# A change to a kernel

A Trainium2 kernel in Tile for eight cores. Each change is traced through the code before it is run; then its result is given, and at the end why.

## The inputs

From the reference program:

~~~python
D_MODEL = 1024
BATCH = 1
SEQ = 1024
DEPTH = 2
CHUNK = 64
N_MIXERS = 2
N_MLSTM = (DEPTH + 1) // 2
N_DIFF = DEPTH // 2
M_HEADS = 4
M_DK = D_MODEL // M_HEADS
M_DV = D_MODEL // M_HEADS
M_CONV = 4
M_IN_COLS = 2 * M_HEADS * M_DK + 2 * M_HEADS * M_DV + 2 * M_HEADS
D_HEADS = 8
D_HD = D_MODEL // (2 * D_HEADS)
D_VD = 2 * D_HD
D_IN_COLS = 3 * D_HEADS * D_VD
Q_BLOCK = 128
REL_BUCKETS = 32
REL_MAX_DIST = 128
D_FF = 2816
FFN_CONV = 3
LN_EPS = 1e-5
DEEPNORM_ALPHA = (2.0 * DEPTH) ** 0.25
DEEPNORM_BETA = (8.0 * DEPTH) ** -0.25
kernel_name = "hybrid_mlstm_diffattn_convffn_trunk"
_drawn_inputs = setup_float32
def setup_float32(seed: int = 0) -> dict:
    key = jax.random.key(0)
    ks = jax.random.split(key, 24)
    f32 = jnp.float32
    nrm = lambda k, shape, s: jax.random.normal(k, shape, f32) * s
    D = D_MODEL
    b_i = nrm(ks[7], (N_MLSTM, M_HEADS), 0.1)
    b_f = jnp.linspace(3.0, 6.0, M_HEADS, dtype=f32)[None, :] + nrm(ks[8], (N_MLSTM, M_HEADS), 0.1)
    return {
        "x": nrm(ks[0], (BATCH, SEQ, D), 1.0),
        "c": nrm(ks[1], (BATCH, D), 1.0),
        "w_ada": nrm(ks[2], (DEPTH, D, 6 * D), 0.1 * D ** -0.5),
        "b_ada": nrm(ks[3], (DEPTH, 6 * D), 0.02),
        "ln_g": 1.0 + nrm(ks[4], (DEPTH, 2, D), 0.02),
        "ln_b": nrm(ks[5], (DEPTH, 2, D), 0.02),
        "m_w_in": nrm(ks[6], (N_MLSTM, D, M_IN_COLS), D ** -0.5),
        "m_b_gate": jnp.concatenate([b_i, b_f], axis=-1),
        "m_conv_w": nrm(ks[9], (N_MLSTM, M_CONV, 2 * M_HEADS * M_DK), M_CONV ** -0.5),
        "m_conv_b": nrm(ks[10], (N_MLSTM, 2 * M_HEADS * M_DK), 0.02),
        "m_norm_g": 1.0 + nrm(ks[11], (N_MLSTM, M_HEADS * M_DV), 0.02),
        "m_w_out": nrm(ks[12], (N_MLSTM, M_HEADS * M_DV, D), DEEPNORM_BETA * (M_HEADS * M_DV) ** -0.5),
        "d_w_in": nrm(ks[13], (N_DIFF, D, D_IN_COLS), D ** -0.5),
        "d_lambda": nrm(ks[14], (N_DIFF, 4, D_HD), 0.1),
        "d_norm_g": 1.0 + nrm(ks[15], (N_DIFF, D_HEADS * D_VD), 0.02),
        "d_w_out": nrm(ks[16], (N_DIFF, D_HEADS * D_VD, D), DEEPNORM_BETA * (D_HEADS * D_VD) ** -0.5),
        "rel_bias": nrm(ks[17], (REL_BUCKETS, D_HEADS), 0.3),
        "f_w_up": nrm(ks[18], (DEPTH, D, 2 * D_FF), D ** -0.5),
        "f_conv_w": nrm(ks[19], (DEPTH, FFN_CONV, 2 * D_FF), FFN_CONV ** -0.5),
        "f_conv_b": nrm(ks[20], (DEPTH, 2 * D_FF), 0.02),
        "f_w_down": nrm(ks[21], (DEPTH, D_FF, D), DEEPNORM_BETA * D_FF ** -0.5),
    }
def setup_float32(seed=0):
    import zlib
    import numpy as np
    out = dict(_drawn_inputs(seed))
    spreads = {}
    factors = {'m_conv_b': 8.0, 'm_norm_g': 8.0, 'd_norm_g': 8.0, 'f_conv_b': 5.935}
    for name, (base, spread) in spreads.items():
        noise = np.random.default_rng([zlib.crc32(name.encode()), seed]).standard_normal(out[name].shape)
        drawn = base * np.exp(spread * noise) if base else spread * noise
        out[name] = __import__('jax').numpy.asarray(drawn.astype(out[name].dtype))
    for name, factor in factors.items():
        out[name] = (out[name] * factor).astype(out[name].dtype)
    return out
def setup_inputs():
    return {k: jnp.asarray(v).astype(jnp.bfloat16) for k, v in setup_float32(0).items()}
~~~

## The kernel

This version passes the check below. Parts that the changes do not touch are left out, as marked.

~~~python
import itertools
import math
from contextlib import ExitStack
import numpy as np
import concourse.bass as bass
from concourse import mybir
BF = mybir.dt.bfloat16
F32 = mybir.dt.float32
I32 = mybir.dt.int32
ACT = mybir.ActivationFunctionType
OP = mybir.AluOpType
AXX = mybir.AxisListType.X
ALPHA = 4.0 ** 0.25
LINIT = 0.8 - 0.6 * math.exp(-0.3)
EPS = 1e-5
NEG = -1e30
G8 = [list(range(8))]
D = 1024
FF = 2816
FB = ((0, 128), (128, 128), (256, 96))
def input_shard_spec():
    return {}
def _bucket(rel):
    n = -rel
    ret = 16 if n < 0 else 0
    n = abs(n)
    if n < 8:
        return ret + n
    big = 8
    for j, edge in enumerate((12, 16, 23, 32, 46, 64, 91)):
        if n >= edge:
            big = 9 + j
    return ret + big
def _onehots():
    oh = np.zeros((32, 383), np.float32)
    for i in range(383):
        oh[_bucket(i - 255), i] += 1.0
    oh[15] -= 1.0
    return oh
def _trineg():
    tri = np.where(np.arange(128)[:, None] > np.arange(128)[None, :], NEG, 0.0)
    mk = np.zeros((2, 128, 2, 128), np.float32)
    mk[0, :, 0], mk[0, :, 1], mk[1, :, 1] = tri, NEG, tri
    return mk
def run(*gens):
    for g in gens:
        for _ in g:
            pass
def kernel(tc, ins, outs):
    nc = tc.nc
    out = outs[0]
    SP, PE, DVE, SC, PL = nc.sync, nc.tensor, nc.vector, nc.scalar, nc.gpsimd
# ... lines 53 to 55 left out
    rpar = (pid // 2) % 2
    order = {mybir.EngineType.PE, mybir.EngineType.Pool, mybir.EngineType.SP}
    with ExitStack() as es:
        cst = es.enter_context(tc.tile_pool(name="cst", bufs=1))
        wk = es.enter_context(tc.tile_pool(name="wk", bufs=2))
        rg = es.enter_context(tc.tile_pool(name="rg", bufs=1))
        pp = es.enter_context(tc.tile_pool(name="pp", bufs=1, space=bass.MemoryType.PSUM))
        dr = es.enter_context(tc.tile_pool(name="dr", bufs=1, space=bass.MemoryType.DRAM))
        guard = [tc.manual_schedule(engines=order)]
        guard[0].__enter__()
        def in_order(*more):
            guard[0].__exit__(None, None, None)
            guard[0] = tc.manual_schedule(engines=order | set(more))
            guard[0].__enter__()
        es.callback(lambda: guard[0].__exit__(None, None, None))
        def mm(w=512, dt=F32):
            return pp.tile([128, w], dt, name="mm", tag="mm", bufs=5)
        def tpt():
            return pp.tile([128, 4, 128], BF, name="tp", tag="tp", bufs=3)
        def smt(shape):
            return pp.tile(shape, F32, name="sm", tag="tp", bufs=3)
        def f512(shape=(128, 512)):
            return wk.tile(list(shape), F32, name="f", tag="f", bufs=6)
        def at(off, shape, dt, name):
            return rg.tile(shape, dt, name=name, offset=off)
        oh_d = nc.inline_tensor(_onehots().astype(mybir.dt.np(BF)), name="relonehot")
        id_d = nc.inline_tensor(np.eye(128, dtype=np.float32), name="ident")
        pm = np.zeros((128, 128), np.float32)
# ... lines 84 to 91 left out
        idb = cst.tile([128, 128], BF, name="idb")
        idf = cst.tile([128, 128], F32, name="idf")
        pmean = cst.tile([128, 128], F32, name="pmean")
        mk = cst.tile([128, 2, 128], F32, name="mk")
        self_ = cst.tile([1, 2, 128], F32, name="self")
        selb = cst.tile([1, 2, 128], BF, name="selb")
        selc = cst.tile([128, 2], F32, name="selc")
# ... lines 99 to 105 left out
        cT = cst.tile([128, 8], BF, name="cT")
        bA = cst.tile([128, 2], BF, name="bA")
        w0 = ins["m_w_in"][0]
        def wcols(start, n):
            return w0[:, bass.ds(start, n)].rearrange("(k p) n -> p k n", p=128)
        SP.dma_start(out=cT[:], in_=ins["c"][0, :].rearrange("(k p) -> p k", p=128))
        SC.dma_start(out=idf[:], in_=id_d[:])
        SP.dma_start(out=wa1[:], in_=ins["w_ada"][0][:, bass.ds(pid * 256, 256)].rearrange("(k p) n -> p k n", p=128))
# ... lines 114 to 124 left out
        bg = cst.tile([128, 2, 1], BF, name="bg")
        SP.dma_start(out=bg[:], in_=ins["m_b_gate"][0].rearrange("(g h) -> g h", h=4)[:, bass.ds(head, 1)].partition_broadcast(128))
        SP.dma_start(out=wkT[:], in_=wcols(1024 + head * 256, 256))
        DVE.memset(pM[:], 0.0)
        SP.dma_start(out=pM[0:8, :], in_=ins["m_conv_w"][0].rearrange("j (s f) -> j s f", s=2)[:, :, bass.ds(head * 256, 256)])
        cbr = at(48128, [1, 2, 256], BF, "cbr")
        SP.dma_start(out=cbr[:], in_=ins["m_conv_b"].rearrange("o (s f) -> o s f", s=2)[:, :, bass.ds(head * 256, 256)])
        SP.dma_start(out=pM[10:11, :], in_=ins["m_norm_g"][0:1, bass.ds(head * 256, 256)])
        SP.dma_start(out=pM[11:12, 0:128], in_=ins["d_norm_g"][0:1, bass.ds(pid * 128, 128)])
        SP.dma_start(out=wqT[:], in_=wcols(head * 256, 256))
        SP.dma_start(out=selc[:], in_=selc_d[bass.ds(half, 1)].rearrange("o p j -> (o p) j"))
        SP.dma_start(out=mk[:], in_=mk_d[bass.ds(half, 1)].rearrange("o p j n -> (o p) j n"))
        for tb in range(4, 8):
            SP.dma_start(out=xt[tb][:], in_=ins["x"][0, tb * 128:(tb + 1) * 128, :])
        SP.dma_start(out=wo[:], in_=wcols(3072 + head * 256, 256))
        SP.dma_start(out=pA[0:4, :], in_=ins["b_ada"][0, bass.ds(pid * 512 + 2048, 512)].rearrange("(k p) -> k p", p=128))
        SP.dma_start(out=pA[4:10, :], in_=ins["b_ada"][1, bass.ds(pid * 768, 768)].rearrange("(k p) -> k p", p=128))
        SP.dma_start(out=pC[0:32, :], in_=ins["ln_g"].rearrange("l j (k p) -> (l j k) p", p=128))
        SP.dma_start(out=pC[32:64, :], in_=ins["ln_b"].rearrange("l j (k p) -> (l j k) p", p=128))
        wa2 = at(20480, [128, 8, 512], BF, "wa2")
        wa3 = at(28672, [128, 8, 768], BF, "wa3")
        SP.dma_start(out=wa2[:], in_=ins["w_ada"][0][:, bass.ds(pid * 512 + 2048, 512)].rearrange("(k p) n -> p k n", p=128))
        SP.dma_start(out=wa3[:], in_=ins["w_ada"][1][:, bass.ds(pid * 768, 768)].rearrange("(k p) n -> p k n", p=128))
        SP.dma_start(out=pmean[:], in_=pm_d[:])
        SP.dma_start(out=pF[0:12, :], in_=ins["f_conv_w"].rearrange("l j (s f) -> (l j) s f", s=2)[:, :, bass.ds(pid * 352, 352)])
        SP.dma_start(out=pF[12:16, :], in_=ins["f_conv_b"].rearrange("l (s f) -> (l s) f", s=2)[:, bass.ds(pid * 352, 352)])
        xres = []
        for X in range(2):
            t = cst.tile([128, 512], BF, name=f"xres{X}")
            for hf in range(2):
                SP.dma_start(out=t[hf * 64:hf * 64 + 64, :], in_=ins["x"][0, bass.ds(pid * 64 + X * 512, 64), hf * 512:hf * 512 + 512])
            xres.append(t)
        wout = [None, None]
        wup = [None, None]
        wdn = [None, None]
        def load_wout(l):
            wout[l] = cst.tile([128, 8, D], BF, name="wout", tag="wout")
            w = ins["m_w_out" if l == 0 else "d_w_out"][0].rearrange("(k p) n -> p k n", p=128)
            for q in range(4):
                SP.dma_start(out=wout[l][:, 2 * q:2 * q + 2, :], in_=w[:, 2 * q:2 * q + 2, :])
        def load_wup(l):
            wup[l] = cst.tile([128, 8, 704], BF, name="wup", tag="wup")
            for s in range(2):
                SP.dma_start(out=wup[l][:, :, s * 352:s * 352 + 352], in_=ins["f_w_up"][l][:, bass.ds(pid * 352 + s * FF, 352)].rearrange("(k p) n -> p k n", p=128))
        def load_wdn(l):
            wdn[l] = [at(6144 * R, [128, 3, D], BF, f"wdn{l}{R}") for R in range(8)]
            for R in range(8):
                for dst, src in (
                    (wdn[l][R][:, 0:2, :], ins["f_w_down"][l, R * 352:R * 352 + 256, :].rearrange("(b p) n -> p b n", p=128)),
                    (wdn[l][R][0:96, 2, :], ins["f_w_down"][l, R * 352 + 256:R * 352 + 352, :]),
                ):
                    d = SP.dma_start(out=dst, in_=src)
                    tc.add_manual_dep(d.ins, last[0].name, mybir.DependencyInfo(mybir.DependencyClass.Sync, mybir.DependencyReason.DATA), reason="paced load")
                yield
        def load_ln(l, j):
            r = []
            for nm in ("ln_g", "ln_b"):
                t = cst.tile([128, 512], BF, name=nm, tag=nm, bufs=2)
                for hf in range(2):
                    SP.dma_start(out=t[hf * 64:hf * 64 + 64, :], in_=ins[nm][l, j, hf * 512:hf * 512 + 512].partition_broadcast(64))
                r.append(t)
            return r
        load_wout(0)
        load_wup(0)
        lnp0 = load_ln(0, 0)
        lnp1 = load_ln(0, 1)
        last = [None]
        tab = cst.tile([32, 1], BF, name="tab")
        SP.dma_start(out=tab[:], in_=ins["rel_bias"][:, bass.ds(pid, 1)])
        ohb = cst.tile([32, 383], BF, name="ohb")
        SP.dma_start(out=ohb[:], in_=oh_d[:])
        dl = cst.tile([128, 4, 64], BF, name="dl")
        SP.dma_start(out=dl[:], in_=ins["d_lambda"][0].partition_broadcast(128))
        DVE.tensor_copy(idb[:], idf[:])
        ln64 = cst.tile([128, 1], F32, name="ln64")
        PL.memset(ln64[:], math.log(64.0))
        one = cst.tile([1, 1], F32, name="one")
        PL.memset(one[:], 1.0)
        epsc = cst.tile([128, 2], F32, name="epsc")
        PL.memset(epsc[:], 0.0)
        PL.memset(epsc[:, 1:2], EPS)
        uT0 = at(75808, [128, 8, 1027], BF, "uT0")
        PL.memset(uT0[:, :, 0:3], 0.0)
        adaA = cst.tile([128, 16], F32, name="adaA")
        adaB = cst.tile([128, 8, 10], F32, name="adaB")
        state = {}
        def open_coll(outs_, n):
            state["g"] = tc.collective(replica_groups=G8, shared_outs=[t[:] for t in outs_], sems=n)
            state["cc"] = state["g"].__enter__()
            state["sems"] = list(state["cc"].sems)
        def close_coll():
            state["g"].__exit__(None, None, None)
        def send(dst, src, **pat):
            sm = state["sems"].pop(0)
            n = state["cc"].remote_dma_broadcast_einops(dst, src, remote_sem=sm, **pat)
            state["cc"].wait_inc(sm, n, acquire=[dst])
        open_coll([adaA, adaB], 2)
        pAs = cst.tile([128, 10], F32, name="pAs")
        th = cst.tile([128, 8], F32, name="cth")
        SC.activation(th[:], cT[:], ACT.Tanh, scale=0.5)
        cs = cst.tile([128, 8], BF, name="cs")
        DVE.scalar_tensor_tensor(th[:], th[:], 1.0, cT[:], OP.add, OP.mult)
        DVE.tensor_scalar(cs[:], th[:], 0.5, None, OP.mult)
        def ada_cols(w, nblk, dst, bias):
            p = smt([128, 16])
            for j in range(nblk):
                for k in range(8):
                    PE.matmul(p[:, j:j + 1], lhsT=w[:, k, j * 128:(j + 1) * 128], rhs=cs[:, k:k + 1], start=k == 0, stop=k == 7)
            return DVE.tensor_tensor(dst, p[:, 0:nblk], bias, OP.add)
        adaA_own = cst.tile([128, 2], F32, name="adaA_own")
        own = ada_cols(wa1, 2, adaA_own[:], bA[:])
        tc.add_manual_dep(first_w.ins, own.ins.name, mybir.DependencyInfo(mybir.DependencyClass.Sync, mybir.DependencyReason.DATA), reason="the small exchange goes first")
        send(adaA[:], adaA_own[:], repeat="R p j -> S p (R j)")
        s0 = cst.tile([128, 8], F32, name="s0")
        DVE.tensor_scalar(s0[:], adaA[:, 8:16], 1.0, None, OP.add)
        uq = [at(92256 + 4192 * X, [128, 8, 2, 131], BF, f"uq{X}") for X in range(2)]
        def xT(X):
            for k in range(8):
# ... lines 243 to 246 left out
                if k % 2:
                    SC.activation(o, p[:], ACT.Identity, bias=adaA[:, k:k + 1], scale=s0[:, k:k + 1])
                else:
                    DVE.tensor_scalar(o, p[:], s0[:, k:k + 1], adaA[:, k:k + 1], OP.mult, OP.add)
                yield
# ... lines 252 to 254 left out
        pFs = cst.tile([128, 48], F32, name="pFs")
        pBs = cst.tile([128, 24], F32, name="pBs")
        def params():
            ps = mm(24, BF)
            for b in range(2):
                PE.transpose(ps[:, b * 12:b * 12 + 12], pM[:, b * 128:b * 128 + 128], idb[0:12, 0:12])
            DVE.tensor_copy(pBs[:], ps[:, 0:24])
        def fparams():
            ps = mm(48, BF)
            for b, (f0, n) in enumerate(FB):
                PE.transpose(ps[0:n, b * 16:16 + b * 16], pF[:, f0:f0 + n], idb[0:16, 0:16])
            DVE.tensor_copy(pFs[:, 0:32], ps[:, 0:32])
            DVE.tensor_copy(pFs[0:96, 32:48], ps[0:96, 32:48])
        diag = at(43008, [128, 2, 2, 4, 128], BF, "diag")
        onesb = at(47104, [1, 512], BF, "onesb")
        PL.memset(onesb[:], 1.0)
        def mpar(row, b):
            return pBs[:, b * 12 + row:b * 12 + row + 1]
        def fpar(row, b, n):
            return pFs[0:n, b * 16 + row:b * 16 + row + 1]
        def ada_rest():
# ... lines 276 to 278 left out
            pCs = cst.tile([128, 64], F32, name="pCs")
# ... lines 280 to 282 left out
            adaB_own = cst.tile([128, 10], F32, name="adaB_own")
# ... lines 284 to 286 left out
            aL0 = cst.tile([128, 32], F32, name="aL0")
            aL1 = cst.tile([128, 48], F32, name="aL1")
# ... lines 289 to 291 left out
            for i, (ln, sh, sc) in enumerate(((0, aL0[:, 8:16], aL0[:, 16:24]), (1, aL1[:, 0:8], aL1[:, 8:16]), (2, aL1[:, 24:32], aL1[:, 32:40]))):
                cS = cst.tile([128, 8], F32, name=f"cS{i}")
                cB = cst.tile([128, 8], F32, name=f"cB{i}")
# ... lines 295 to 299 left out
            for i, g in enumerate((aL0[:, 0:8], aL0[:, 24:32], aL1[:, 16:24], aL1[:, 40:48])):
                hi = cst.tile([128, 8], BF, name=f"ghi{i}")
                lo = cst.tile([128, 8], BF, name=f"glo{i}")
# ... lines 303 to 306 left out
        def gate_tile(hi, lo):
            p = mm()
            for k in range(8):
                o = p[(k // 4) * 64:(k // 4) * 64 + 64, (k % 4) * 128:(k % 4) * 128 + 128]
                for i, v in enumerate((hi, lo)):
                    PE.matmul(o, lhsT=v[:, k:k + 1].to_broadcast([128, 64]), rhs=idb[:], start=i == 0, stop=i == 1, skip_group_check=True)
            t = cst.tile([128, 512], F32, name="G1", tag="G1", bufs=2)
            SC.activation(t[:], p[:], ACT.Copy, bias=1.0)
            return t
        def rsqrt(y, h, n):
            i = wk.tile([128, 4], I32, name="nwi", tag="nwi")
            t = wk.tile([128, 4], F32, name="nwt", tag="nwt")
            i, t = i[:, 0:n], t[:, 0:n]
            DVE.tensor_scalar(i, h.bitcast(I32), 1, None, OP.logical_shift_right)
            DVE.tensor_scalar(y.bitcast(I32), i, -1.0, float(0x5EF759DF), OP.mult, OP.add)
            for _ in range(2):
                if n == 1:
                    DVE.scalar_tensor_tensor(t, y, y, h, OP.mult, OP.mult)
                else:
                    DVE.tensor_tensor(t, y, y, OP.mult)
                    DVE.tensor_tensor(t, t, h, OP.mult)
                DVE.scalar_tensor_tensor(y, t, 1.5, y, OP.subtract, OP.mult)
        resid = [None, None]
        def urgent(g):
            while True:
                with tc.high_priority():
                    try:
                        next(g)
                    except StopIteration:
                        return
                yield
        def layer_norm(*a, **kw):
            return urgent(layer_norm_(*a, **kw))
        def layer_norm_(ybox, X, G1, lnp, coef, dst, final=False):
# ... lines 341 to 344 left out
            st = wk.tile([128, 6], F32, name="st", tag="st")
            DVE.bn_stats(st[:], z[:])
            mv = wk.tile([128, 2], F32, name="mv", tag="mv")
# ... lines 348 to 353 left out
            ms = wk.tile([128, 4], F32, name="ms", tag="ms")
# ... lines 355 to 360 left out
            xh = wk.tile([128, 512], BF, name="xh", tag="xh")
            if final:
                for c in (range(0, 512, 256) if X else (slice(0, 512),)):
                    c = c if X == 0 else slice(c, c + 256)
                    DVE.scalar_tensor_tensor(xh[:, c], z[:, c], ms[:, 3:4], lnp[1][:, c], OP.mult, OP.add)
                    send(dst[:, :, c], xh[:, c], repeat="R p f -> S p R f")
# ... lines 367 to 373 left out
            uo = wk.tile([128, 8, 64], BF, name="uo", tag="uo")
            cS, cB = coef
            for k in range(8):
                src = p[k % 4 // 2][:, k % 2, (k // 4) * 64:(k // 4) * 64 + 64]
                if k % 4 // 2:
                    DVE.tensor_scalar(uo[:, k], src, cS[:, k:k + 1], cB[:, k:k + 1], OP.mult, OP.add)
                else:
                    SC.activation(uo[:, k], src, ACT.Identity, bias=cB[:, k:k + 1], scale=cS[:, k:k + 1])
            send(dst[:], uo[:], repeat="R p k t -> S p R k t" if len(dst.shape) == 4 else "R p k t -> S p k (R t)")
            nx = cst.tile([128, 512], F32, name=f"xr{X}", tag=f"xr{X}")
            DVE.tensor_scalar(nx[:], z[:], ms[:, 0:1], ms[:, 3:4], OP.subtract, OP.mult)
            xres[X] = nx
            def scale_shift():
                PL.tensor_tensor(nx[:], nx[:], lnp[0][:], OP.mult)
                PL.tensor_tensor(nx[:], nx[:], lnp[1][:], OP.add)
            resid[X] = scale_shift
            yield
        def out_proj(l, X, lhs, ybox):
            y = mm()
            for k in range(8):
                for hf in range(2):
                    last[0] = PE.matmul(y[hf * 64:hf * 64 + 64, :], lhsT=lhs(k), rhs=wout[l][:, k, hf * 512:hf * 512 + 512], start=k == 0, stop=k == 7, skip_group_check=True).ins
                if k == 3:
                    yield
            ybox.append(y)
        fhal = [cst.tile([128, 6, 2], BF, name=f"fhal{l}") for l in range(2)]
        for l in range(2):
            PL.memset(fhal[l][:], 0.0)
        def ffn_up(l, X, ug, hid):
            def finish(b, n, ge, ya, eng):
                act = wk.tile([128, 512], BF, name="act", tag="act", bufs=3)
                eng.tensor_tensor(act[0:n, :], ge[0:n, :], ya[0:n, :], OP.mult)
                send(hid[X][b][:], act[0:n, :], rearrange="R p (S t) -> S p R t")
            def gelu(n, y):
                ge = f512()
                SC.activation(ge[0:n, :], y[0:n, :], ACT.Gelu)
                box["ge"] = ge
                return ge
            late = None
            for b, (f0, n) in enumerate(FB):
                ys = []
                for s in range(2):
                    p = mm()
                    for k in range(8):
                        last[0] = PE.matmul(p[0:n, :], lhsT=wup[l][:, k, s * 352 + f0:s * 352 + f0 + n], rhs=ug[X][:, :, k, :], start=k == 0, stop=k == 7).ins
                    yield
                    xs = wk.tile([128, 514], BF, name="fxs", tag="fxs", bufs=3)
                    w = [fpar(l * 6 + j * 2 + s, b, n) for j in range(3)]
                    DVE.tensor_copy(xs[0:n, 0:2], fhal[l][0:n, s * 3 + b, :])
                    SC.copy(xs[0:n, 2:514], p[0:n, :])
                    y = f512()
                    SC.activation(y[0:n, :], p[0:n, :], ACT.Identity, bias=fpar(12 + l * 2 + s, b, n), scale=w[2])
                    if late:
                        pb, pn, yg, ya = late
                        finish(pb, pn, gelu(pn, yg), ya, PL)
                        late = None
                    DVE.scalar_tensor_tensor(y[0:n, :], xs[0:n, 1:513], w[1], y[0:n, :], OP.mult, OP.add)
                    DVE.scalar_tensor_tensor(y[0:n, :], xs[0:n, 0:512], w[0], y[0:n, :], OP.mult, OP.add)
                    if X == 0:
                        DVE.tensor_copy(fhal[l][0:n, s * 3 + b, :], xs[0:n, 512:514])
                    ys.append(y)
                    if s == 1:
                        if b == 2:
                            finish(b, n, gelu(n, y), ys[0], DVE)
                        else:
                            late = (b, n, y, ys[0])
                    yield
        def ffn_down(l, X, hid, ybox):
            y = mm()
            for b, (_, n) in enumerate(FB):
                for R in range(8):
                    for hf in range(2):
                        last[0] = PE.matmul(y[hf * 64:hf * 64 + 64, :], lhsT=hid[X][b][:, R], rhs=wdn[l][R][0:n, b, hf * 512:hf * 512 + 512], start=b + R == 0, stop=b == 2 and R == 7, skip_group_check=True).ins
                    if R % 4 == 3 and b * 8 + R < 23:
                        yield
            ybox.append(y)
        kT = at(100640, [128, 2, 1024], BF, "kT")
        qT = at(104736, [128, 2, 512], BF, "qT")
        V = at(106784, [128, 8, 257], BF, "V")
        P0 = [at(110912, [128, 4, 256], BF, "P0a"), at(112960, [128, 8, 256], BF, "P0b")]
        tho = [at(117056 + 1024 * X, [128, 2, 256], BF, f"tho{X}") for X in range(2)]
        nMb = [at(119104 + 1024 * X, [128, 256], F32, f"nMb{X}") for X in range(2)]
        nMd = [at(121152 + 2048 * X, [128, 2, 2, 128], F32, f"nMd{X}") for X in range(2)]
        rnM = at(125248, [1, 512], BF, "rnM")
        num = [at(126272 + 2080 * X, [128, 2, 257], F32, f"num{X}") for X in range(2)]
        rB = at(53248, [1, 512], F32, "rB")
        ra = at(55296, [1, 512], F32, "ra")
        rM = at(57344, [1, 512], F32, "rM")
        rfl = at(51200, [1, 512], F32, "rfl")
        PL.memset(V[:, :, 256:257], 1.0)
        mhal = cst.tile([128, 2, 3], BF, name="mhal")
        PL.memset(mhal[:], 0.0)
        acol = cst.tile([128, 8], F32, name="acol")
        flo = [cst.tile([128, 2], F32, name=f"flo{X}") for X in range(2)]
        cr = cst.tile([1, 2], F32, name="cr")
        carry = [0.0, 0.0]
        ones = one[:].to_broadcast([1, 512])
        def conv_silu(dst, s, b, xs, shape):
            n = shape[-1]
            size = n * (shape[1] if len(shape) == 3 else 1)
            y = mm(size)
            yv = y[:].rearrange("p (i t) -> p i t", t=n) if len(shape) == 3 else y[:]
            for j in range(4):
                last[0] = PE.matmul(yv, lhsT=diag[:, s, b, j], rhs=xs[..., j:j + n], start=j == 0, stop=False).ins
            PE.matmul(y[:], lhsT=cbr[0:1, s, b * 128:b * 128 + 128], rhs=onesb[0:1, 0:size], start=False, stop=True)
            t = f512((128, size))
            SC.activation(t[:], y[:], ACT.Tanh, scale=0.5)
            DVE.scalar_tensor_tensor(dst, t[:], 1.0, y[:], OP.add, OP.mult)
        def proj0(X):
            t0 = X * 512
            gt = wk.tile([128, 4, 2], F32, name="gt", tag="gt")
# ... lines 485 to 492 left out
            with tc.high_priority():
                f = gt[:, :, 1]
                sm = wk.tile([128, 8], F32, name="smg", tag="smg")
                DVE.scalar_tensor_tensor(sm[:, 0:4], f, -1.0, f, OP.mult, OP.max)
                SC.activation(sm[:, 4:8], sm[:, 0:4], ACT.Exp, scale=-1.0)
                e, t = sm[:, 4:8], wk.tile([128, 3, 4], F32, name="lnt", tag="lnt")
# ... lines 499 to 508 left out
            def kblk(b):
                p = mm()
                for k in range(8):
                    last[0] = PE.matmul(p[:], lhsT=wkT[:, k, b * 128:b * 128 + 128], rhs=uT0[:, k, 3 + t0:515 + t0], start=k == 0, stop=k == 7).ins
                xs = wk.tile([128, 515], BF, name="mxs", tag="fxs", bufs=3)
                SC.copy(xs[:, 3:515], p[:])
                DVE.tensor_copy(xs[:, 0:3], mhal[:, b, :])
                if X == 0:
                    DVE.tensor_copy(mhal[:, b, :], xs[:, 512:515])
                return lambda: conv_silu(kT[:, b, t0:t0 + 512], 1, b, xs[:], [128, 512])
            def qblk(b):
                p = mm(262)
                for k in range(8):
                    last[0] = PE.matmul(p[:], lhsT=wqT[:, k, b * 128:b * 128 + 128], rhs=uq[X][:, k, :, :].rearrange("p i t -> p (i t)"), start=k == 0, stop=k == 7).ins
                xs = wk.tile([128, 2, 131], BF, name="qxs", tag="qxs")
                DVE.tensor_copy(xs[:], p[:].rearrange("p (i t) -> p i t", t=131))
                return lambda: conv_silu(qT[:, b, X * 256:X * 256 + 256], 0, b, xs[:], [128, 2, 128])
            def place_gates():
                with tc.high_priority():
# ... lines 528 to 545 left out
                    fs = wk.tile([128, 2, 2], F32, name="fsel", tag="fsel")
# ... lines 547 to 553 left out
            with tc.high_priority():
                row = [pp.tile([1, 512], F32, name="mm", tag="mm", bufs=5) for _ in range(2)]
# ... lines 556 to 561 left out
                if X == 0:
                    DVE.tensor_copy(cr[:, 0:1], rB[:, 511:512])
                    DVE.tensor_copy(cr[:, 1:2], rM[:, 511:512])
                    carry[0], carry[1] = cr[:, 0:1], cr[:, 1:2]
                DVE.tensor_scalar(rnM[:], rM[:], -1.0, None, OP.mult)
                DVE.tensor_tensor(rfl[:], rnM[:], rB[:], OP.subtract)
            yield
# ... lines 569 to 574 left out
            for i in range(2):
                p = mm(256)
                for k in range(8):
                    last[0] = PE.matmul(p[:], lhsT=uq[X][:, k, i, 3:131], rhs=wo[:, k, :], start=k == 0, stop=k == 7).ins
                SC.activation(tho[X][:, i, :], p[:], ACT.Tanh, scale=0.5)
                if i == 0:
                    cq()
                    place_gates()
                yield
            DVE.tensor_scalar(tho[X][:], tho[X][:], 1.0, None, OP.add)
        def scores0(X):
            for m in range(2 * X + 2):
                i0 = 1 if m == 2 * X + 1 else 0
                w = 256 - 128 * i0
                p = mm().rearrange("p (s n) -> p s n", s=2)
                W = wk.tile([128, 2, 256], BF, name="W", tag="W")
                for s in range(2):
                    sb = 2 * m + s
                    for b in range(2):
                        last[0] = PE.matmul(p[:, s, 0:w], lhsT=kT[:, b, sb * 128:sb * 128 + 128], rhs=qT[:, b, X * 256 + 256 - w:X * 256 + 256], start=b == 0, stop=b == 1).ins
                    a = acol[:, sb:sb + 1]
                    if m < 2 * X:
                        SC.activation(W[:, s, :], nMb[X][:], ACT.Exp, bias=a)
                    elif i0 == 0:
                        SC.activation(W[:, s, 0:128], nMd[X][:, 0, s], ACT.Exp, bias=a)
                        SC.activation(W[:, s, 128:256], nMb[X][:, 128:256], ACT.Exp, bias=a)
                    else:
                        SC.activation(W[:, s, 0:128], nMd[X][:, 1, s], ACT.Exp, bias=a)
                DVE.tensor_tensor(P0[X][:, 2 * m:2 * m + 2, 256 - w:256], p[:, :, 0:w], W[:, :, 0:w], OP.mult)
                yield
        def av0(X, hrecv):
            ssq = wk.tile([128, 4], F32, name="ssq", tag="ssq")
            box["ssq0"] = ssq
            for i in range(2):
                p = mm(257)
                n = 4 * X + 2 * i + 2
                for s in range(n):
                    last[0] = PE.matmul(p[:], lhsT=P0[X][:, s, i * 128:i * 128 + 128], rhs=V[:, s, :], start=s == 0, stop=s == n - 1).ins
                DVE.tensor_copy(num[X][:, i], p[:])
                jk = wk.tile([128, 256], BF, name="jk", tag="jk", bufs=1)
# ... lines 615 to 617 left out
            dd = wk.tile([128, 2], F32, name="dd", tag="dd")
# ... lines 619 to 623 left out
            rs = wk.tile([128, 4], F32, name="rs", tag="rs")
            rsqrt(rs[:, 0:2], dd[:], 2)
            hs = wk.tile([128, 2, 256], BF, name="hs0", tag="uo")
# ... lines 627 to 633 left out
            hT = wk.tile([128, 2, 2, 2, 2, 64], BF, name="hT0", tag="hT")
            for b in range(2):
                src = p[b][:, 0:2].rearrange("p i (h t) -> p i h t", t=64)
                for jj in range(2):
                    if b:
                        SC.activation(hT[:, :, jj, :, b], src, ACT.Copy, scale=mpar(10, b))
                    else:
                        DVE.tensor_scalar(hT[:, :, jj, :, b], src, mpar(10, b), None, OP.mult)
            send(hrecv[:], hT[:].rearrange("p i j h b t -> p (i j h b t)"), rearrange="R p (S f) -> S p R f")
            yield
        def take_h0(hrecv):
            t = wk.tile([128, 4, 128], BF, name="hsel", tag="uo")
            PL.tensor_copy(t[:], hrecv[:].rearrange("p (h j) f -> p h j f", j=2)[:, :, bass.ds(rpar, 1), :].rearrange("p h j f -> p h (j f)"))
            return lambda k: t[:, k // 2, (k % 2) * 64:(k % 2) * 64 + 64]
        params()
        PL.tensor_copy(selb[:], self_[:])
        for sd in range(2):
            for b in range(2):
                PL.tensor_tensor(
                    diag[:, sd, b],
                    idb[:].unsqueeze(1).to_broadcast([128, 4, 128]),
                    pBs[:, b * 12 + sd:b * 12 + sd + 7:2].unsqueeze(2).to_broadcast([128, 4, 128]),
                    OP.mult,
                )
        DVE.tensor_scalar(pBs[:, 10:23:12], pBs[:, 10:23:12], 0.5, None, OP.mult)
        def chain(*gens):
            for g in gens:
                yield from g
        def sched(main, plan):
            for i, _ in enumerate(main):
                for g in plan.get(i, ()):
                    if callable(g):
                        g()
                    else:
                        next(g, None)
        xb = xT(1)
        sched(proj0(0), {3: (xb,), 4: (xb,), 5: (xb,), 6: (xb,), 7: (xb,), 8: (xb, xb), 9: (xb, xb)})
        run(xb)
        hrA = at(49152, [128, 8, 128], BF, "hrA")
        box = {}
        def lam():
            lq = f512((128, 2, 64))
            DVE.tensor_tensor(lq[:], dl[:, 0:4:2], dl[:, 1:4:2], OP.mult)
            ls = cst.tile([128, 2], F32, name="ls")
            DVE.tensor_reduce(out=ls[:], in_=lq[:], op=OP.add, axis=AXX)
            SC.activation(ls[:], ls[:], ACT.Exp)
            nlam = cst.tile([128, 1], F32, name="nlam")
            DVE.tensor_tensor(nlam[:], ls[:, 1:2], ls[:, 0:1], OP.subtract)
            DVE.tensor_scalar(nlam[:], nlam[:], -LINIT, None, OP.add)
            box["nlam"] = nlam
        def rest():
            box["ada"] = ada_rest()
            fparams()
            close_coll()
            open_coll([hrA], 1)
        def mk_g(n, i):
            def f():
                box[n] = gate_tile(*box["ada"][1][i])
            return f
        paced = load_wdn(0)
        scA, avA = scores0(0), urgent(av0(0, hrA))
        def oproj_ln(l, X, lhs_, G, lnp, cf, dst):
            y = []
            yield from out_proj(l, X, lhs_(), y)
            yield from layer_norm(y, X, G, lnp, cf, dst)
        def down_ln(l, X, hid_, G, lnp, cf, dst, final=False):
            y = []
            yield from ffn_down(l, X, hid_, y)
            yield from layer_norm(y, X, G, lnp, cf, dst, final)
        def oproj_a():
            box["lnA"] = oproj_ln(0, 0, lambda: take_h0(hrA), box["G1"], lnp0, box["ada"][0][0], ug[0])
            next(box["lnA"])
            next(box["lnA"])
        hrB = at(51200, [128, 8, 128], BF, "hrB")
        ug = [at(59392 + 8192 * X, [128, 8, 8, 64], BF, f"ug0{X}") for X in range(2)]
        hid = [[at(53248 + 1024 * (3 * X + b), [n, 8, 64], BF, f"hid0{X}{b}") for b, (_, n) in enumerate(FB)] for X in range(2)]
        u1 = [at(75808 + 8192 * X, [128, 8, 512], BF, f"u1{X}") for X in range(2)]
        def swap3():
            close_coll()
            open_coll([hrB, *ug, *hid[0], *hid[1], *u1], 11)
        sched(proj0(1), {0: (paced, rest), 1: (paced, scA), 2: (paced, scA), 3: (paced, avA), 4: (avA,), 5: (avA, paced), 6: (avA,), 7: (mk_g("G1", 0), oproj_a, swap3), 8: (paced, lam, lambda: next(box["lnA"])), 9: (paced, lambda: next(box["lnA"]))})
        coef, gates = box["ada"]
        win1 = at(92256, [128, 8, 384], BF, "win1")
        def load_win1():
            for s in range(3):
                d = SP.dma_start(out=win1[:, :, s * 128:s * 128 + 128], in_=ins["d_w_in"][0][:, bass.ds(pid * 128 + s * 1024, 128)].rearrange("(k p) n -> p k n", p=128))
                tc.add_manual_dep(d.ins, last[0].name, mybir.DependencyInfo(mybir.DependencyClass.Sync, mybir.DependencyReason.DATA), reason="paced load")
        def prep1():
            p = mm(383)
            PE.matmul(p[:], lhsT=tab[:].to_broadcast([32, 128]), rhs=ohb[:], start=True, stop=True)
            r = f512((128, 383))
            DVE.tensor_copy(r[:], p[:])
            sk = dr.tile([128 * 383], F32, name="skew")
            SP.dma_start(out=sk[:].rearrange("(p n) -> p n", n=383), in_=r[:])
            t = at(102496, [128, 256], F32, "skt")
            SP.dma_start(out=t[:], in_=sk[127:127 + 128 * 382].rearrange("(p n) -> p n", n=382)[:, 0:256])
            return t
        def prep_bias(t):
            DVE.memset(t[0:64, 192:256], NEG)
            hi = cst.tile([128, 256], BF, name="dbias")
            DVE.tensor_copy(hi[:], t[:])
            return hi
# ... lines 736 to 742 left out
        def proj1(X):
            t0 = X * 512
            u = u1[X]
            for blk in range(2):
                p = mm()
                for k in range(8):
                    last[0] = PE.matmul(p[:], lhsT=win1[:, k, blk * 128:blk * 128 + 128], rhs=u[:, k, :], start=k == 0, stop=k == 7).ins
                if blk == 0:
                    for c in range(2):
                        r = slice(c * 64, c * 64 + 64)
                        SC.activation(qz[r, c, t0:t0 + 512], p[r, :], ACT.Copy, scale=0.125)
                else:
                    SC.copy(kT1[:, t0:t0 + 512], p[:])
                yield
            p = mm()
            for tb in range(4):
                for k in range(8):
                    last[0] = PE.matmul(p[:, tb * 128:tb * 128 + 128], lhsT=u[:, k, tb * 128:tb * 128 + 128], rhs=win1[:, k, 256:384], start=k == 0, stop=k == 7, skip_group_check=True).ins
                if tb % 2:
                    yield
            SC.copy(V1[:, 4 * X:4 * X + 4, :], p[:].rearrange("p (a b) -> p a b", b=128))
        def attn1(X, hrecv):
            ssq = wk.tile([128, 4], F32, name="ssq", tag="ssq")
            box["ssq1"] = ssq
            rcp, sums = {}, {}
            def logits(g):
# ... lines 769 to 771 left out
                mx = wk.tile([128, 2, 2], F32, name="mx", tag="mx", bufs=3)
                nm = wk.tile([128, 2], F32, name="nm", tag="nm", bufs=3)
                sm = wk.tile([128, 2, 2], F32, name="sms", tag="sms", bufs=3)
                for c in range(2):
                    lhs = qz[:, c, g * 128:g * 128 + 128]
                    ps = []
                    for i in range(nch):
# ... lines 779 to 781 left out
                        b0 = max(blo, n0)
                        last[0] = PE.matmul(p[:, 0:n1 - n0], lhsT=lhs, rhs=kT1[:, n0:n1], start=True, stop=b0 >= n1, skip_group_check=True).ins
                        if b0 < n1:
                            o = b0 - (g - 1) * 128
                            PE.matmul(p[:, b0 - n0:n1 - n0], lhsT=idb[:], rhs=dbias[:, o:o + n1 - b0], start=False, stop=True, skip_group_check=True)
                        DVE.tensor_reduce(out=mx[:, c, i:i + 1], in_=p[:, 0:n1 - n0], op=OP.max, axis=AXX)
                    if nch == 2:
                        DVE.tensor_scalar(nm[:, c:c + 1], mx[:, c, 0:1], mx[:, c, 1:2], -1.0, OP.max, OP.mult)
                    else:
                        DVE.tensor_scalar(nm[:, c:c + 1], mx[:, c, 0:1], -1.0, None, OP.mult)
                    for i, (p, n0, n1) in enumerate(ps):
                        SC.activation(Pc[g % 2][:, c, n0:n1], p[:, 0:n1 - n0], ACT.Exp, bias=nm[:, c:c + 1], accum_out=sm[:, c, i:i + 1])
                sums[g] = (sm, nch, kmax)
            def mix(g):
                sm, nch, kmax = sums[g]
                s = wk.tile([128, 2], F32, name="s2", tag="s2", bufs=3)
                if nch == 2:
                    DVE.tensor_reduce(out=s[:], in_=sm[:], op=OP.add, axis=AXX)
                else:
                    DVE.tensor_copy(s[:], sm[:, :, 0])
                r = wk.tile([128, 4], F32, name="rcp", tag="rcp", bufs=3)
                DVE.reciprocal(r[:, 0:2], s[:])
                DVE.scalar_tensor_tensor(r[:, 2:3], s[:, 0:1], nlam[:], r[:, 1:2], OP.mult, OP.mult)
                DVE.scalar_tensor_tensor(pd[g % 3][:, 0:kmax], Pc[g % 2][:, 1, 0:kmax], r[:, 2:3], Pc[g % 2][:, 0, 0:kmax], OP.mult, OP.add)
                rcp[g] = r
            def values(g):
# ... lines 808 to 815 left out
                for kb in range(g + 1):
                    last[0] = PE.matmul(p[:], lhsT=PTt[g % 2][:, kb], rhs=V1[:, kb, :], start=kb == 0, stop=kb == g).ins
                SC.activation(oo[X][:, tb], p[:], ACT.Copy, scale=rcp[g][:, 0:1])
                jk = wk.tile([128, 256], BF, name="jk", tag="jk", bufs=1)
# ... lines 820 to 841 left out
            rs = wk.tile([128, 4], F32, name="rs", tag="rs")
            rsqrt(rs[:], ssq[:], 4)
            hs = wk.tile([128, 4, 128], BF, name="hs1", tag="uo")
            for tb in range(4):
                DVE.tensor_scalar(hs[:, tb], oo[X][:, tb], rs[:, tb:tb + 1], None, OP.mult)
            yield
            p = tpt()
            for tb in range(4):
                PE.transpose(p[:, tb], hs[:, tb], idb[:])
            hT = wk.tile([128, 512], BF, name="hT1", tag="hT")
            DVE.tensor_scalar(hT[:], p[:].rearrange("p a b -> p (a b)"), mpar(11, 0), 1.0 - LINIT, OP.mult, OP.mult)
            send(hrecv[:], hT[:], rearrange="R p (S t) -> S p R t")
            yield
        def do_prep():
            box["p"] = prep1()
        def do_bias():
            box["dbias"] = prep_bias(box["p"])
        def table(f, src):
            SC.activation(th[0:1, 0:1], src[0:1, 0:1], f)
        lnA = box["lnA"]
        avB = urgent(av0(1, hrB))
        scB = chain(scores0(1), avB)
        sched(itertools.islice(scB, 7), {2: (paced,), 5: (mk_g("G2", 1), do_prep)})
        run(lnA)
        run(paced)
        nlam = box["nlam"]
        PL.memset(qz[:], 0.0)
        def take_b():
            box["hB"] = take_h0(hrB)
        lnB = oproj_ln(0, 1, lambda: box["hB"], box["G1"], lnp0, coef[0], ug[1])
        dA = down_ln(0, 0, hid, box["G2"], lnp1, coef[1], u1[0])
        in_order(mybir.EngineType.DVE, mybir.EngineType.Activation)
        table(ACT.Gelu, box["ssq0"])
        sched(ffn_up(0, 0, ug, hid), {0: (resid[0],), 2: (scB,), 4: (take_b,), 8: (lnB,), 9: (lnB, load_win1), 10: (lnB,)})
        load_wout(1)
        next(dA)
        next(dA)
        next(lnB)
        next(dA)
        next(dA)
        sched(ffn_up(0, 1, ug, hid), {0: (dA, dA), 1: (resid[1],), 2: (dA,), 3: (do_bias,), 4: (dA,), 6: (lambda: resid[0](),)})
        run(dA)
        lnp2 = load_ln(1, 0)
        load_wup(1)
        mk_g("G3", 2)()
        lnp3 = None
        dB = down_ln(0, 1, hid, box["G2"], lnp1, coef[1], u1[1])
        table(ACT.Exp, box["ge"])
        in_order()
        dbias = box["dbias"]
        run(proj1(0))
        for _ in range(6):
            next(dB)
        hr = [at(49152 + 1024 * X, [128, 8, 64], BF, f"hr1{X}") for X in range(2)]
        hid = [[at(53248 + 1024 * (3 * X + b), [n, 8, 64], BF, f"hid1{X}{b}") for b, (_, n) in enumerate(FB)] for X in range(2)]
        ug = [at(59392 + 8192 * X, [128, 8, 8, 64], BF, f"ug1{X}") for X in range(2)]
        gth = [at(75808 + 8192 * X, [128, 8, 512], BF, f"gth{X}") for X in range(2)]
        def swap():
            close_coll()
            open_coll([hr[0]], 1)
        atA = attn1(0, hr[0])
        paced = load_wdn(1)
        p1 = proj1(1)
        def p1_end():
            run(p1)
        sched(atA, {1: (dB,), 2: (dB, dB, lambda: resid[1](), swap), 4: (paced,), 5: (paced,), 6: (p1, p1, paced), 7: (p1, p1_end)})
        lnp3 = load_ln(1, 1)
        mk_g("G4", 3)()
        close_coll()
        open_coll([hr[1], *ug, *hid[0], *hid[1], *gth], 12)
        lnA = oproj_ln(1, 0, lambda: lambda k: hr[0][:, k], box["G3"], lnp2, coef[2], ug[0])
        upA = ffn_up(1, 0, ug, hid)
        sched(attn1(1, hr[1]), {0: (lnA, paced), 1: (lnA, paced), 2: (paced,), 3: (lnA, paced), 4: (paced,), 5: (lnA, lambda: resid[0]()), 7: (upA, upA)})
        run(paced)
        lnB = oproj_ln(1, 1, lambda: lambda k: hr[1][:, k], box["G3"], lnp2, coef[2], ug[1])
        dA = down_ln(1, 0, hid, box["G4"], lnp3, None, gth[0], True)
        in_order(mybir.EngineType.DVE, mybir.EngineType.Activation)
        table(ACT.Gelu, box["ssq1"])
        sched(upA, {0: (lnB,), 1: (lnB,), 3: (lnB,), 5: (lnB,)})
        for _ in range(4):
            next(dA)
        def store(X, c0, n):
            for hf in range(2):
                (SP if hf else SC).dma_start(
                    out=out[0, X * 512:X * 512 + 512, hf * 512 + c0:hf * 512 + c0 + n].rearrange("(r t) f -> t r f", t=64),
                    in_=gth[X][hf * 64:hf * 64 + 64, :, c0:c0 + n],
                )
        sched(ffn_up(1, 1, ug, hid), {0: (dA, dA, resid[1]), 2: (dA,)})
        run(dA)
        run(down_ln(1, 1, hid, box["G4"], lnp3, None, gth[1], True))
        store(0, 0, 512)
        store(1, 0, 256)
        store(1, 256, 256)
        close_coll()
~~~

## The check

Each version is built for the chip and then run in the instruction-level simulator with its race detector on. The run must end, and the outputs must be finite and agree with the reference within bounds. A version can fail by a data race, a semaphore race, a deadlock, NaN or inf, wrong values, a read of memory that it has not written, or a refusal by the build. The simulator fills memory that was never written with NaN and refuses most reads of bytes that still belong to an earlier tile. Tile gives a tile its slot at its first write; tiles of one tag take their slots in the order in which the code first writes them, while other ready work may be reordered; a deadlock over slots is found when the kernel is built.

## Change 1, to the kernel above

~~~diff
--- before.py
+++ after.py
@@ -157,11 +157,16 @@
         wout = [None, None]
         wup = [None, None]
         wdn = [None, None]
+        def behind(d):
+            tc.add_manual_dep(d.ins, last[0].name, mybir.DependencyInfo(mybir.DependencyClass.Sync, mybir.DependencyReason.DATA), reason="paced load")
+        last = [None]
         def load_wout(l):
             wout[l] = cst.tile([128, 8, D], BF, name="wout", tag="wout")
             w = ins["m_w_out" if l == 0 else "d_w_out"][0].rearrange("(k p) n -> p k n", p=128)
             for q in range(4):
-                SP.dma_start(out=wout[l][:, 2 * q:2 * q + 2, :], in_=w[:, 2 * q:2 * q + 2, :])
+                d = SP.dma_start(out=wout[l][:, 2 * q:2 * q + 2, :], in_=w[:, 2 * q:2 * q + 2, :])
+                if l and q == 0:
+                    behind(d)
         def load_wup(l):
             wup[l] = cst.tile([128, 8, 704], BF, name="wup", tag="wup")
             for s in range(2):
@@ -188,7 +193,6 @@
         load_wup(0)
         lnp0 = load_ln(0, 0)
         lnp1 = load_ln(0, 1)
-        last = [None]
         tab = cst.tile([32, 1], BF, name="tab")
         SP.dma_start(out=tab[:], in_=ins["rel_bias"][:, bass.ds(pid, 1)])
         ohb = cst.tile([32, 383], BF, name="ohb")
@@ -427,8 +431,9 @@
                         pb, pn, yg, ya = late
                         finish(pb, pn, gelu(pn, yg), ya, PL)
                         late = None
-                    DVE.scalar_tensor_tensor(y[0:n, :], xs[0:n, 1:513], w[1], y[0:n, :], OP.mult, OP.add)
-                    DVE.scalar_tensor_tensor(y[0:n, :], xs[0:n, 0:512], w[0], y[0:n, :], OP.mult, OP.add)
+                    ce = PL if X == 0 and (b, s) == (2, 1) else DVE
+                    ce.scalar_tensor_tensor(y[0:n, :], xs[0:n, 1:513], w[1], y[0:n, :], OP.mult, OP.add)
+                    ce.scalar_tensor_tensor(y[0:n, :], xs[0:n, 0:512], w[0], y[0:n, :], OP.mult, OP.add)
                     if X == 0:
                         DVE.tensor_copy(fhal[l][0:n, s * 3 + b, :], xs[0:n, 512:514])
                     ys.append(y)
@@ -872,14 +877,13 @@
         dA = down_ln(0, 0, hid, box["G2"], lnp1, coef[1], u1[0])
         in_order(mybir.EngineType.DVE, mybir.EngineType.Activation)
         table(ACT.Gelu, box["ssq0"])
-        sched(ffn_up(0, 0, ug, hid), {0: (resid[0],), 2: (scB,), 4: (take_b,), 8: (lnB,), 9: (lnB, load_win1), 10: (lnB,)})
-        load_wout(1)
+        sched(ffn_up(0, 0, ug, hid), {0: (resid[0],), 2: (scB,), 4: (take_b,), 8: (lnB,), 9: (lnB,), 10: (lnB,)})
         next(dA)
         next(dA)
         next(lnB)
-        next(dA)
-        next(dA)
-        sched(ffn_up(0, 1, ug, hid), {0: (dA, dA), 1: (resid[1],), 2: (dA,), 3: (do_bias,), 4: (dA,), 6: (lambda: resid[0](),)})
+        for _ in range(4):
+            next(dA)
+        sched(ffn_up(0, 1, ug, hid), {0: (load_win1,), 1: (resid[1],), 2: (dA,), 3: (do_bias,), 4: (dA,), 6: (lambda: resid[0](), lambda: load_wout(1))})
         run(dA)
         lnp2 = load_ln(1, 0)
         load_wup(1)
@@ -917,7 +921,10 @@
         dA = down_ln(1, 0, hid, box["G4"], lnp3, None, gth[0], True)
         in_order(mybir.EngineType.DVE, mybir.EngineType.Activation)
         table(ACT.Gelu, box["ssq1"])
-        sched(upA, {0: (lnB,), 1: (lnB,), 3: (lnB,), 5: (lnB,)})
+        sched(upA, {3: (lnB,), 5: (lnB,), 8: (lnB,)})
+        next(dA)
+        next(dA)
+        next(lnB)
         for _ in range(4):
             next(dA)
         def store(X, c0, n):
@@ -926,7 +933,7 @@
                     out=out[0, X * 512:X * 512 + 512, hf * 512 + c0:hf * 512 + c0 + n].rearrange("(r t) f -> t r f", t=64),
                     in_=gth[X][hf * 64:hf * 64 + 64, :, c0:c0 + n],
                 )
-        sched(ffn_up(1, 1, ug, hid), {0: (dA, dA, resid[1]), 2: (dA,)})
+        sched(ffn_up(1, 1, ug, hid), {0: (resid[1],), 2: (dA,)})
         run(dA)
         run(down_ln(1, 1, hid, box["G4"], lnp3, None, gth[1], True))
         store(0, 0, 512)
~~~

### Trace

1. Hunks in order.
 - Hunk 1 adds `behind(d)`, moves `last = [None]` up, and makes the first quarter of `load_wout(1)` wait on `last[0]` (cst tag "wout", SP queue).
 - Hunk 2 deletes the old `last = [None]`.
 - Hunk 3 puts two `scalar_tensor_tensor` of `ffn_up` on `PL` when X is 0 and (b, s) is (2, 1): `y` (tag "f"), `xs` (tag "fxs"), scalars from `pFs`.
 - Hunk 4 moves `load_win1` and `load_wout(1)` into the plan of `ffn_up(0, 1)`, and steps `dA` earlier.
 - Hunk 5 moves the `lnB` steps in layer 1 to ticks 3, 5, 8 and after the loop, with two `dA` steps before the last.
 - Hunk 6 removes two `dA` steps from tick 0 of `ffn_up(1, 1)`.

2. Hunks 1 and 2. Does any path reach `last[0].name` while it is None? `load_wout(0)` runs with `l` equal to 0, so `if l and q == 0` is false. `load_wout(1)` runs at tick 6 of `ffn_up(0, 1)`, where `last[0]` is a matmul emitted just before. `out_proj`, `ffn_up` and `load_wdn` close over the same list, which is now bound once. Closed. The edge has the form already used in `load_wdn`.

3. The slot of `wout`. Tag "wout" in `cst` has one buffer, so `wout[1]` takes the bytes of `wout[0]`. The last readers of `wout[0]` are the matmuls of `out_proj(0, 1, ...)` inside `lnB`. `out_proj` yields once, at k = 3, and its second half is emitted on the second step of `lnB`, at tick 9 of `ffn_up(0, 0)`. The load comes well after that in program order, and Tile orders the write after those reads. The only reader of `wout[1]` is `out_proj(1, ...)`, stepped first in `attn1(1, hr[1])`, after the list entry is set. Quarters 1 to 3 have no manual edge, but their data dependences are Tile's own, so the missing edge only concerns pacing.

4. Can the new SP edge close a cycle? SP is in manual order. `load_win1` waits on a matmul of block (0, 0) of `ffn_up(0, 1)`; that matmul needs `wup[0]` and `ug[1]`, both produced by earlier instructions. `load_wout(1)` at tick 6 waits on the matmuls of block (1, 1), which is b = 1, s = 1. Those need nothing that SP issues after the load. The SP work that follows is `load_ln(1, 0)` and `load_wup(1)`, first needed by layer 1. No cycle.

5. `load_win1` bytes: `win1` is at 92256, 8 × 384 × 2 = 6144 bytes, so up to 98400. The old tenants are `uq[0]` and `uq[1]`, last read in `proj0(1)`, long before. The neighbour `u1` ends at 75808 + 16384 = 92192, which does not reach 92256. Closed.

6. `PL.scalar_tensor_tensor`: does it touch PSUM? `xs` comes from `wk`, `y` from `f512()` in `wk`, and `w` from `pFs` in `cst`. All are SBUF; `p` is read only by SC. The Trainium skill (GPSIMD Engine Reference) states that this engine has no PSUM access, and the operands respect that. The types are bf16 `xs`, fp32 scalar and fp32 `y`, the mix DVE handles, and 96 partitions from 0. The skill does not list this opcode for GpSimd among its common operations, nor exclude it; this remains a small refusal risk.

7. Who writes those operands? `xs[0:96, 0:2]` by DVE, `xs[0:96, 2:514]` by SC, `y[0:96]` by SC. For b = 2 the scalar column is `b * 16 + row`, 32 to 47, written for partitions 0 to 95 by `fparams`. The slices 1:513 and 0:512 stay inside the 514 columns. Everything read is written.

8. Two consecutive PL instructions on `y`: the second reads what the first wrote. The skill warns that Q7 cores are not held to each other, so a read of another core's partitions would need a wait. Here both use partitions 0 to 95 from the same start, so each core reads its own share, and Tile emits the dependence as well. Afterwards `gelu(n, y)` on SC reads `y`; this is a cross-engine dependence tracked through the tile. `DVE.tensor_copy(fhal...)` only reads `xs`, as PL does.

9. Pool order. Late work of b = 1 is finished in block (2, 0), before the new PL pair of block (2, 1). The chain is then PL conv, SC Gelu, DVE product, send of `hid[0][2]`. Each link is emitted after the one it waits on, and SC and DVE are in code order too. No later Pool instruction is needed by the PL pair. This closes.

10. Step counts in layer 0. `ffn_down` yields at positions b * 8 + R = 3, 7, 11, 15, 19: five times. `lnA` takes 2 + 1 + 1 steps before `resid[0]` is used, so `layer_norm` yields three times after the single yield of `out_proj`. `dA` therefore needs 8 steps to set its `resid[0]`. Old: 2 + 2 + 2 + 1 + 1 = 8. New: 2 + 4 + tick 2 + tick 4 = 8. At tick 6 `resid[0]()` finds the new closure. `lnB` has 3 + 1 = 4 steps, so `resid[1]` is set when the plan dictionary is built.

11. Is `hid[0][2]` available to the earlier `dA`? Its send is emitted at the end of `ffn_up(0, 0)`, before the first `next(dA)`, on every core in the same order. PE may wait there for the other cores, but their sends stand ahead of their own corresponding wait. No cross-core cycle.

12. Layer 1. `upA` was stepped twice, so ten ticks 0 to 9 remain; ticks 3, 5 and 8 exist. `lnB` gets 3 + 1 = 4 steps, as before, so `ug[1]` is sent before `ffn_up(1, 1)` and `resid[1]` is set. `dA` gets 2 + 4 + 1 = 7, formerly 4 + 2 + 1 = 7, then `run(dA)`.

13. Semaphores: `send` pops them in program order. The first group stays at 11 sends, the second at 12 (one `hr`, two `ug`, six `hid`, one for `gth[0]`, two for `gth[1]`). Each send keeps its own semaphore, and the order is the same on all cores.

14. Slots with the longer `lnB`. Its PSUM `y` lives from tick 3 to tick 5, alongside about two `ffn_up` blocks: within the five "mm" buffers. For tag "f", six buffers: if `lnB` holds one or two through ticks 5 to 9 (the lines are partly left out), the late pair, `y` of (2, 0) and its Gelu tile bring the count to five or six. Does the `y` of (2, 1) then wait for ever? The SC Gelu releases `yg`, and the Pool product of b = 1, emitted earlier, releases the other two. No later instruction is involved, so the wait ends. The "ms" tile of `dA` comes after the last `lnB` step.

15. Forecast: the step counts, send counts and reader orders all come out even. The riskiest new access is the PL pair on `y`, closed by the SBUF `f512()` and `wk` tiles and the following `gelu(n, y)` dependence. The residual doubt is builder acceptance of that opcode on Pool and the unseen tile holdings in `layer_norm_`. A pass is expected.

Verdict before the run: it passes the check (chance of passing: 82 in 100).

### Result

The version was refused by the build.

~~~text
ValueError: I-1438: Engine Pool is invalid for TensorScalarPtr instruction. Must be DVE. A scalar_tensor_tensor runs only on the Vector engine (DVE), and the compiler refuses the program. Use nc.vector.scalar_tensor_tensor
~~~

## Trying a fix

The build refuses a TensorScalarPtr instruction on Pool: a `scalar_tensor_tensor` runs only on DVE. Step 6 left this open as a doubt. Hunk 3 sets `ce = PL` when X is 0 and (b, s) is (2, 1), so both `ce.scalar_tensor_tensor` lines reach Pool in each layer; every other printed call of that opcode is on DVE. A repair that keeps the move to Pool has to form the two taps from an opcode Pool accepts. `PL.tensor_tensor` already builds `diag` from bf16 data and a broadcast fp32 column, so each tap becomes a product into an fp32 scratch tile and an add onto `y`. Going back to DVE would also build, but would give up the move to Pool. The other blocks keep their DVE lines.

~~~diff
--- before.py
+++ after.py
@@ -432,7 +432,12 @@
                         finish(pb, pn, gelu(pn, yg), ya, PL)
                         late = None
-                    ce = PL if X == 0 and (b, s) == (2, 1) else DVE
-                    ce.scalar_tensor_tensor(y[0:n, :], xs[0:n, 1:513], w[1], y[0:n, :], OP.mult, OP.add)
-                    ce.scalar_tensor_tensor(y[0:n, :], xs[0:n, 0:512], w[0], y[0:n, :], OP.mult, OP.add)
+                    if X == 0 and (b, s) == (2, 1):
+                        tap = f512()
+                        for j in (1, 0):
+                            PL.tensor_tensor(tap[0:n, :], xs[0:n, j:j + 512], w[j].to_broadcast([n, 512]), OP.mult)
+                            PL.tensor_tensor(y[0:n, :], y[0:n, :], tap[0:n, :], OP.add)
+                    else:
+                        DVE.scalar_tensor_tensor(y[0:n, :], xs[0:n, 1:513], w[1], y[0:n, :], OP.mult, OP.add)
+                        DVE.scalar_tensor_tensor(y[0:n, :], xs[0:n, 0:512], w[0], y[0:n, :], OP.mult, OP.add)
                     if X == 0:
                         DVE.tensor_copy(fhal[l][0:n, s * 3 + b, :], xs[0:n, 512:514])
~~~

Pool now gets only `tensor_tensor`, on SBUF operands that all start at partition 0, so the refusal goes. The new risk is the tag "f" with six buffers: both `y` tiles of b = 2, `tap` and the Gelu tile make four, and `layer_norm_` likely holds one or two. The late pair of b = 1 is released by earlier instructions. That fits, but a fault elsewhere in the change, hidden by the refusal, remains possible. Chance of passing: 79 in 100.

The patched version passed the check.

The pass confirms that the four `PL.tensor_tensor` instructions in place of the two refused ones build and agree with the reference, and that the rest of the change passes with them. The patch cures the fault and keeps the taps on Pool, at the price of a scratch tile `tap` and two more instructions. "Pool now gets only `tensor_tensor`" holds for the taps alone: Pool also has `PL.memset` and `PL.tensor_copy`. The reading of `layer_norm_` is a guess at left-out lines; nothing was run on a chip.

## Why change 1 failed

The opcode and the engine decide the case together: a `scalar_tensor_tensor` runs only on DVE, whatever its operands. The rule comes from the build's message. Before the change both taps were written `DVE.scalar_tensor_tensor`, and the Pool arithmetic of `ffn_up` was the `eng.tensor_tensor` in `finish`, a form that builds.

On a chip. The build refuses this version, so no program exists and nothing reaches a chip.

The trace in hindsight. Step 6 went wrong in its weighing. It checked memory and dtypes and left the opcode as "a small refusal risk". The printed code gave a strong sign: each other `scalar_tensor_tensor` shown is on `DVE`, while each `PL` call shown is `memset`, `tensor_copy` or `tensor_tensor`. That made this the one new pair of opcode and engine in the diff. It did not prove refusal, since the rule stands in the message. Step 15 named the doubt and still expected a pass.

Step 12 holds: its counts are right, and it names the `run(dA)` that supplies the rest. Step 10 gives a weak reason for a right count. `run(lnA)` exhausts `lnA` before `resid[0]` is used, so its 2 + 1 + 1 steps do not show how often `layer_norm` yields. The four steps of `lnB` before the change are better evidence: the fourth is a bare `next(lnB)`, and `resid[1]` is then read for the next plan with no further step of `lnB`.

Step 14 called the "f" count safe with `layer_norm_` partly left out. The patched version takes one more tile of that tag in block (2, 1) and still passed, so the six buffers sufficed there.

To carry over. When a change moves an instruction to another engine, check first that this opcode is accepted there; legal operands do not show it. In this case `scalar_tensor_tensor` is for DVE only, while `tensor_tensor` on SBUF operands builds on Pool.
